# A change to a kernel

A Trainium2 kernel in raw Bass. Each change is traced through the code before it is run; then its result is given, and at the end why.

## The inputs

From the reference program:

~~~python
D_MODEL = 1024
BATCH = 1
SEQ = 256
DEPTH = 2
HEAD_DIM = 64
D_MIX = D_MODEL
RWKV_HEADS = (3 * D_MIX) // (8 * HEAD_DIM)
D_RWKV = RWKV_HEADS * HEAD_DIM
ATTN_HEADS = (3 * D_MIX) // (8 * HEAD_DIM)
D_ATTN = ATTN_HEADS * HEAD_DIM
D_CONV = D_MIX - D_RWKV - D_ATTN
DECAY_LORA = 32
ICLR_LORA = 32
GATE_LORA = 64
CONV_WIDTH = 31
DILATED_PATTERNS = ((128, 1), (512, 4), (2048, 16))
ATTN_BLOCK = 128
D_FF = 2816
NORM_EPS = 1e-6
RWKV_GN_EPS = 64e-5
CONV_LN_EPS = 1e-5
D_SHIFT = 3 * D_RWKV + DECAY_LORA + ICLR_LORA + GATE_LORA
D_IN = D_SHIFT + 3 * D_ATTN + 2 * D_CONV
DEPTH_2 = 1
D_MIX_2 = D_MODEL
ATTN_WIDTH = D_MIX_2 // 2
CONV_WIDTH_2 = D_MIX_2 // 4
POOL_WIDTH = D_MIX_2 - ATTN_WIDTH - CONV_WIDTH_2
N_ATTN_HEADS = ATTN_WIDTH // HEAD_DIM
POOL_WINDOWS = (2, 4, 8, 16)
N_POOL_GROUPS = len(POOL_WINDOWS)
POOL_GROUP = POOL_WIDTH // N_POOL_GROUPS
CONV_K = 3
MOBA_BLOCK = 256
MOBA_TOP_K = 3
NUM_BUCKETS = 32
MAX_DISTANCE = 1024
LN_EPS = 1e-5
NEG_INF = -1e30
def setup_inputs(seed=0):
    out = dict(first_inputs(seed))
    for name, value in second_inputs(seed + 1).items():
        if name != "x":
            out[name + "_2"] = value
    return out
def setup_inputs(seed=0):
    import zlib
    import numpy as np
    out = dict(_drawn_inputs(seed))
    spreads = {}
    factors = {'rwkv_w2': 4.036,
     'rwkv_k_k': 3.358,
     'rwkv_ln_b': 7.518,
     'attn_q_norm': 5.203,
     'attn_k_norm': 5.025,
     'conv_dw_b': 3.351,
     'conv_ln_b': 7.426,
     'ln1_g_2': 2.835}
    for name, (base, spread) in spreads.items():
        noise = np.random.default_rng([zlib.crc32(name.encode()), seed]).standard_normal(out[name].shape)
        drawn = base * np.exp(spread * noise) if base else spread * noise
        out[name] = __import__('jax').numpy.asarray(drawn.astype(out[name].dtype))
    for name, factor in factors.items():
        out[name] = (out[name] * factor).astype(out[name].dtype)
    return out
~~~

## The kernel

This version passes the check below. Parts that the changes do not touch are left out, as marked.

~~~python
from contextlib import ExitStack
import numpy as np
import concourse.bass as bass
from concourse import mybir
F32 = mybir.dt.float32
F32R = mybir.dt.float32r
ALU = mybir.AluOpType
ACT = mybir.ActivationFunctionType
AX = mybir.AxisListType.X
P = 128
SEQ, D, DEPTH = 256, 1024, 2
NT = SEQ // P
# ... lines 13 to 19 left out
NH1, NH2 = 6, 8
# ... lines 21 to 26 left out
SLOTS = ["gate0", "up0", "down0", "gate1", "up1", "down1"]
# ... lines 28 to 33 left out
assert GROUPS == 11 and NCH == 23 and DEPTH == 2
# ... lines 35 to 37 left out
    rows, at = {}, 0
# ... lines 39 to 46 left out
B_TAP2, B_BIAS, B_CONV, B_POOL, B_ROWS = 0, 44, 88, 94, 96
def constants():
    s = np.arange(P)[:, None]
    t = np.arange(P)[None, :]
    same = lambda n: (s // n == t // n)
    f = lambda m: m.astype(np.float32)
    strict, incl = f((s < t) & same(CHUNK)), f((s <= t) & same(CHUNK))
    parts = {
        "ident": np.eye(P, dtype=np.float32),
# ... lines 56 to 62 left out
        "scan": np.broadcast_to(f(np.arange(SEQ) % CHUNK != 0), (P, SEQ)),
# ... lines 64 to 71 left out
    parts["poolw"] = np.concatenate(
        [np.concatenate([np.broadcast_to(1.0 / np.minimum(pos, w), (64, SEQ)) for w in pair], 0)
         for pair in ((2, 4), (8, 16))], 1)
    at, cols = 0, {}
# ... lines 76 to 84 left out
    hot = np.zeros((33, 384), np.float32)
    hot[bucket, np.arange(384)] = (d >= 0)
    hot[32] = np.where(d < 0, NEG, 0.0)
    heads = f(np.arange(12 * 64)[None, :] // 64 == np.arange(12)[:, None])
    return packed, cols, hot, heads
# ... lines 90 to 114 left out
def build(nc, a, out):
    packed_cols = constants()[1]
    ctx = ExitStack()
    with ctx:
        def sb(name, shape):
            return ctx.enter_context(nc.sbuf_tensor(name, shape, F32))
        loaded = {n: ctx.enter_context(nc.semaphore(f"loaded_{n}")) for n in SLOTS}
        high = {n: ctx.enter_context(nc.semaphore(f"high_{n}")) for n in SLOTS}
        split = {n: ctx.enter_context(nc.semaphore(f"split_{n}")) for n in SLOTS}
        used = {n: ctx.enter_context(nc.semaphore(f"used_{n}")) for n in KINDS}
        arrived = ctx.enter_context(nc.semaphore("arrived"))
        cleared = ctx.enter_context(nc.semaphore("cleared"))
        ident_in = ctx.enter_context(nc.semaphore("ident_in"))
        consts_in = ctx.enter_context(nc.semaphore("consts_in"))
        x_in = ctx.enter_context(nc.semaphore("x_in"))
        rows_in = ctx.enter_context(nc.semaphore("rows_in"))
# ... lines 131 to 136 stand in the diff
        bias_in = ctx.enter_context(nc.semaphore("bias_in"))
        over = ctx.enter_context(nc.semaphore("over"))
        resumed = ctx.enter_context(nc.semaphore("resumed"))
        lora_in = ctx.enter_context(nc.semaphore("lora_in"))
        slot_free = ctx.enter_context(nc.semaphore("slot_free"))
        stored = ctx.enter_context(nc.semaphore("stored"))
        names = """gain_picked gain_psum gain_ready rows_picked params_psum params_ready squares_done rms_root normed turned
            h_high h_low prod_done ff_high mix_high mix_low silu_done ff_ready x_updated  proj_ready dve_link
            act_link pool_link shifted lora_acts lora_mm decay_sig iclr_sig gate_copied cum_ready exps_done
            kk_sq kk_sum kk_root kk_inv kk_spread rw_ready bonus_sq bonus_mm bonus_ready tok_mm tok_copied_a tok_copied_d
            mats_mm mats_ready a_mm d_ready dt_ready inv_seed copy_mm add_mm copy_done add_done
            pav_mm pav_done mat_mm mat_done sa_mm sa_done st_mm st_done cend_ready y_mm y_copied
# ... lines 149 to 155 stand in the diff
        slot = {n: sb(f"w_{n}", [P, 2048]) for n in SLOTS}
        x = sb("x", [P, NT, D])
        proj = sb("proj", [P, NCH, SEQ + 1])
        mix = sb("mix", [P, KC, SEQ])
        cst = sb("cst", [P, list(packed_cols.values())[-1][1]])
        rows = sb("rows", [P, DEPTH, P])
        row_now = sb("row_now", [P, P])
        par = sb("par", [P, P])
        lora_w = sb("lora_w", [P, 384])
        small = sb("small", [P, 96])
        hot = sb("hot", [33, 384])
        heads = sb("heads", [12, 12 * 64])
        work_at = (nc.sbuf_base + 31) // 32 * 32
        work = sb("work", [P, WORK])
        pair_at = (nc.sbuf_base + 31) // 32 * 32
        hT = [ctx.enter_context(nc.sbuf_tensor(f"hT_{n}", [P, KC, SEQ], F32R)) for n in ("hi", "lo")]
# ... lines 172 to 177 left out
        psum = [ctx.enter_context(nc.psum_tensor(f"bank{i}", [P, 512], F32)) for i in range(8)]
        def area(at, *shape):
            n = int(np.prod(shape))
            v = work[:, at:at + n]
            if len(shape) == 2:
                v = v.rearrange("p (a b) -> p a b", a=shape[0])
            if len(shape) == 3:
                v = v.rearrange("p (a b c) -> p a b c", a=shape[0], b=shape[1])
            if len(shape) == 4:
                v = v.rearrange("p (a b c d) -> p a b c d", a=shape[0], b=shape[1], c=shape[2])
            return v, at + n
# ... lines 189 to 191 left out
        ident, pairs, ones = const("ident"), const("pair"), const("ones")
        o_ffn = 14336
        silu, o = area(o_ffn, 2, 512)
        prod, o = area(o, 512)
        taps, o = area(o, 2, 2, 512)
        hN, _ = area(o_ffn, NT, D)
# ... lines 198 to 229 left out
        logit = spare[:, 24 * P:24 * P + 768].rearrange("p (a b) -> p a b", a=2)
        probT, _ = area(6 * SEQ, 2, 384)
        o = o_chain
        pav, o = area(o, NT, 384)
        mat_, o = area(o, NT, 384)
        satok, o = area(o, NT, 384)
        ysb, o = area(o, 3, SEQ)
        assert o <= o_chain + 2 * 12 * P
        nine = lambda at: spare[:, at:at + 9 * P].rearrange("p (a b c) -> p a b c", a=3, b=3)
        state = nine(0)
        cend = nine(9 * P)
        ysq, o = area(12288, 3, SEQ)
        gninv = area(o, SEQ)[0][0:6, :]
        par2, o = area(o_ffn + 3584, 4, 44)
        par2c, o = area(o, 8)
        tap_now, o = area(o, 2, 4, 2, 2)
# ... lines 246 to 252 stand in the diff
        wpool, o = area(20184, 2, P)
        assert o <= WORK
        avtok2, o = area(4096, NT, 512)
        logit2, o = area(o, 2, 384)
        probT2, o = area(o, 2, 384)
        cz, o = area(o, 2, SEQ)
        pl, o = area(o, 2, 2, SEQ)
        assert o <= 8192
        rstd = small[:, 0:8]
        eps = {n: small[:, 8 + i:9 + i] for i, n in enumerate(("norm", "gn", "ln", "kk"))}
        amax, anmax, asum, arec = (small[:, 12 + 16 * i:28 + 16 * i].rearrange("p (h t) -> p h t", t=NT)
                                   for i in range(4))
        unused = small[:, 92:93]
        lnbias = small[:, 93:95]
        lnstat = small[:, 76:88].rearrange("p (a b) -> p a b", a=2)
# ... lines 268 to 273 stand in the diff
        class Chain:
            def __init__(self, eng, sem):
                self.eng, self.sem, self.n = eng, sem, 0
            def __call__(self, ins):
                self.n += 1
                ins.then_inc(self.sem, 1)
                self.eng.wait_ge(self.sem, self.n)
        class Uses:
            def __init__(self, layer, per_layer):
                self.base = lambda n: layer * per_layer[n]
                self.n = dict.fromkeys(SLOTS + KINDS, 0)
            def now(self, name, more=0):
                return self.base(name) + (more + self.n[name] + 1)
            def ffn(self):
                for n in SLOTS:
                    self.n[n] += 6 if n.endswith("0") else 5
# ... lines 290 to 300 left out
        def act_high(act, uses, sl, more=0, more_kind=0, kind=None):
# ... lines 302 to 304 left out
            act.activation(staged[kind][0][:, :], slot[sl][:, :], ACT.Copy).then_inc(high[sl], 1)
        def dve_low(dve, uses, sl, more=0, kind=None):
            kind = kind or sl[:-1]
            dve.wait_ge(high[sl], uses.now(sl, more))
            dve.tensor_tensor(staged[kind][1][:, :], slot[sl][:, :], staged[kind][0][:, :].bitcast(F32),
                              ALU.subtract).then_inc(split[sl], 1)
        def tile_ready(pe, uses, sl, more=0):
            pe.wait_ge(split[sl], uses.now(sl, more) + 1)
# ... lines 313 to 319 left out
        def fill(sp, uses, name, src, more=0):
            n = uses.now(name, more)
            sp.wait_ge(split[name], n)
            sp.sem_inc(slot_free, 1)
            width = src.shape[2]
            dst = slot[name][:, :].rearrange("p (c n) -> p c n", n=width)
            sp.dma_start(dst, src).then_inc(loaded[name], 16)
# ... lines 327 to 330 left out
        def sp_ffn(sp, uses, l, wg, g0, wu, u0, wd):
            def gu(g, par_, more=0):
                fill(sp, uses, f"gate{par_}", columns(wg, l, g * 256 + g0), more)
                fill(sp, uses, f"up{par_}", columns(wu, l, g * 256 + u0), more)
            def dn(g, par_, more=0):
                fill(sp, uses, f"down{par_}", krows(wd, l, g * 256), more)
# ... lines 337 to 339 left out
            with sp.Fori(0, LOOPS) as it:
# ... lines 341 to 348 left out
        def sp_proj(sp, uses, l, w, per, starts):
            with sp.Fori(0, 2) as it:
                for j in range(per):
                    fill(sp, uses, PROJ_SLOTS[j], columns(w, l, starts(it, j) * P), it)
            uses.each(PROJ_SLOTS[:per], 2)
        def sp_out(sp, uses, l, w, slots, pairs_):
            for sl, pair in zip(slots, pairs_):
                fill(sp, uses, sl, krows(w, l, pair * 256))
# ... lines 357 to 481 left out
        def pe_turn(pe, n, src, ready, count=None):
            for c in range(KC):
                for t in range(NT):
# ... lines 485 to 487 left out
                    mm = pe.transpose(psum[4 + c // 2][:, at:at + P], src[:, t, c * P:(c + 1) * P], ident)
                if c % 2 == 1:
                    mm.then_inc(S["turned"], 1)
        def act_turned(act, n, gain):
            for c in range(KC):
# ... lines 493 to 495 left out
                act.activation(hT[0][:, c, :], src, ACT.Copy, scale=col(gain, c) if gain else 1.0)\
# ... lines 497 to 555 left out
        def act_mixed(act, lo, hi):
            act.activation(hT[0][:, lo:hi, :], mix[:, lo:hi, :], ACT.Copy).then_inc(S["mix_high"], 1)
# ... lines 558 to 562 left out
        class PeAttention:
# ... lines 564 to 574 left out
            def turn(self, h):
# ... lines 576 to 579 left out
                for i in range(3):
                    mm = pe.transpose(psum[self.b_turn[h % n]][:, i * P:(i + 1) * P],
                                      self.logit[:, h % 2, i * P:(i + 1) * P], ident)
# ... lines 583 to 619 left out
        def act_attention(act, nh, logit_, probT_, banks, to, beside=lambda h: None):
# ... lines 621 to 626 left out
            def copy(h):
# ... lines 628 to 630 left out
                act.activation(probT_[:, h % 2, :], psum[b_turn[h % len(b_turn)]][:, 0:384], ACT.Copy)\
                   .then_inc(S["pt_done"], 1)
            def out_(pair):
                act.wait_ge(S["av_mm"], 2 * pair + 2)
                act.activation(mix[:, to + pair, :], psum[b_value[pair % len(b_value)]][:, 0:SEQ], ACT.Copy)\
# ... lines 636 to 653 left out
            flat = src.rearrange("p a b -> p (a b)")
            pe.matmul(psum[first][:, :], mat, flat[:, 0:512], start=True, stop=True)
            return pe.matmul(psum[first + 1][:, 0:SEQ], mat, flat[:, 512:768], start=True, stop=True)
        TOK = [(w, t) for w in range(5) for t in range(NT)]
        TOK_BANK = [6, 2, 3, 7, 0, 1, 6, 2, 3, 7]
        BANKS1 = ((4, 5), (6,), (7,))
        BANKS2 = ((0, 1), (2,), (3,))
        def spread_heads(pe, n, banks, src):
            for c in range(n // 2):
                mm = pe.matmul(psum[banks[c // 2]][:, (c % 2) * SEQ:(c % 2 + 1) * SEQ],
                               heads[0:n, c * P:(c + 1) * P], src,
                               start=True, stop=True)
            return mm
        def sum_heads(pe, n, bank, src):
            for c in range(n // 2):
                mm = pe.matmul(psum[bank][0:n, 0:SEQ], const("pick")[:, 10 - 2 * c:10 - 2 * c + n], src[:, c, :],
# ... lines 670 to 676 stand in the diff
                if first == 4:
                    pe.wait_ge(S["kk_sq"], 1)
                    sum_heads(pe, 6, 6, tmp).then_inc(S["kk_sum"], 1)
                    pe.wait_ge(S["qk_sq"], 1)
                    sum_heads(pe, 12, 7, qsq).then_inc(S["qk_sum"], 1)
                for c in range(3):
                    b, cols_ = bank_pair(c)
                    rhs = src[lo:hi, :] if src is not None else sh[lo:hi, LORA, :]
                    mm = pe.matmul(psum[first + b][:, cols_], lora_w[lo:hi, c * P:(c + 1) * P], rhs,
                                   start=True, stop=True)
                mm.then_inc(S["lora_mm"], 1)
            pe.wait_ge(S["kk_inv"], 1)
            pe.wait_ge(S["iclr_sig"], 3)
            spread_heads(pe, 6, (2, 3), kkinv).then_inc(S["kk_spread"], 1)
            pe.wait_ge(S["qk_inv"], 1)
            pe.wait_ge(S["decay_sig"], 3)
            spread_heads(pe, 12, (7, 0, 1), qkinv).then_inc(S["qk_spread"], 1)
            pe.wait_ge(S["rw_ready"], 1)
            for n, (w, t) in enumerate(TOK):
# ... lines 696 to 702 left out
                for c in range(3):
# ... lines 704 to 709 left out
                    mm = pe.transpose(psum[TOK_BANK[n]][:, c * P:(c + 1) * P], src, ident)
# ... lines 711 to 717 left out
            for p in range(12):
# ... lines 719 to 733 left out
                if p % 4 == 3:
# ... lines 735 to 738 left out
                    for i in range(4):
                        mm = pe.transpose(psum[3][:, i * P:(i + 1) * P], mats[:, 4 * b + i, 0, :], ident)
                    mm.then_inc(S["a_mm"], 1)
            attention.value(NH1 - 1)
            for step, b, kind, n, dst, lhs, rhs, needs, _ in CHAIN:
# ... lines 744 to 757 left out
                for i in range(4):
                    at, q = slice(i * P, (i + 1) * P), 4 * b + i
                    if rhs is None:
                        src = mats[:, q, 0, :] if lhs == "AT" else chain[lhs][:, q, :]
                        mm = pe.transpose(bank[:, at], src, ident)
# ... lines 763 to 836 left out
                    values_of(1)
            pe.wait_ge(S["sa_done"], 4)
            for c in range(3):
                y_of(1, c).then_inc(S["y_mm"], 1)
            pe.wait_ge(S["cl_root"], 1)
            for c in range(3):
                pe.wait_ge(S["y_copied"], c + 1)
                pe.matmul(psum[3 + c][:, 0:SEQ], pairs, ysb[:, c, :], start=True, stop=True).then_inc(S["gn_mean"], 1)
            pe.wait_ge(S["gn_sq"], 3)
            sum_heads(pe, 6, 0, ysq).then_inc(S["gn_var"], 1)
            def ready(k):
                if k == 1:
                    pe.wait_ge(S["gn_inv"], 1)
                    spread_heads(pe, 6, (1, 2), gninv).then_inc(S["gn_spread"], 1)
                pe.wait_ge(S["mix_low"], (1, 1, 2, 4)[k])
            for k in range(4):
# ... lines 853 to 858 stand in the diff
            act.activation(lact[64:128, :], sh[64:128, LORA, :], ACT.Sigmoid).then_inc(S["lora_acts"], 1)
            act.activation(lact[0:32, :], sh[0:32, LORA, :], ACT.Tanh).then_inc(S["lora_acts"], 1)
            act.wait_ge(S["shifted"], 4)
            for c in range(3):
                ins = act.activation(tmp[:, c, :], sh[:, K + c, :], ACT.Square, scale=col("rwkv_k_k", c))
            ins.then_inc(S["kk_sq"], 1)
            act.activation(qsq, proj[:, AQ:AQ + 6, 1:], ACT.Square).then_inc(S["qk_sq"], 1)
            act.wait_ge(S["lora_mm"], 2)
            for c in range(3):
                b, cols_ = bank_pair(c)
                act.activation(ld[:, c, :], psum[b][:, cols_], ACT.Sigmoid, bias=col("rwkv_w0", c))\
                   .then_inc(S["decay_sig"], 1)
                act.activation(iclr[:, c, :], psum[2 + b][:, cols_], ACT.Sigmoid, bias=col("rwkv_a0", c))\
                   .then_inc(S["iclr_sig"], 1)
            act.wait_ge(S["kk_sum"], 1)
            act.activation(kkinv, psum[6][0:6, 0:SEQ], ACT.Sqrt, bias=eps["kk"][0:6, :]).then_inc(S["kk_root"], 1)
# ... lines 875 to 878 left out
            for v, at in three(4):
                act.activation(gate[:, at, :], v, ACT.Copy).then_inc(S["gate_copied"], 1)
# ... lines 881 to 885 left out
            for n in range(0, 10, 2):
# ... lines 887 to 889 left out
                act.activation(dst, psum[TOK_BANK[n]][:, 0:384], ACT.Copy).then_inc(S["tok_copied_a"], 1)
            act_attention(act, NH1, logit, probT, BANKS1, 3)
            for step, b, kind, n, dst, *_ in CHAIN:
                if kind == "copy":
                    act.wait_ge(S["copy_mm"], n + 1)
                    act.activation(chain[dst][:, 4 * b:4 * b + 4, :],
                                   psum[n % 4][:, :].rearrange("p (a b) -> p a b", a=4), ACT.Copy)\
                       .then_inc(S["copy_done"], 1)
            for t in range(NT):
                act.wait_ge(S["pav_mm"], t + 1)
                act.activation(pav[:, t, :], psum[t][:, 0:384], ACT.Copy).then_inc(S["pav_done"], 1)
            for t in range(NT):
                act.wait_ge(S["mat_mm"], t + 1)
                act.activation(mat_[:, t, :], psum[2 + t][:, 0:384], ACT.Copy).then_inc(S["mat_done"], 1)
            for ch in range(4):
                t, rows_ = ch // 2, slice(64 * (ch % 2), 64 * (ch % 2) + 64)
                act.wait_ge(S["sa_mm"], ch + 1)
                act.activation(satok[rows_, t, :], psum[4 + t][rows_, 0:384], ACT.Copy).then_inc(S["sa_done"], 1)
# ... lines 908 to 911 left out
            for c in range(3):
                act.wait_ge(S["y_mm"], c + 1)
                act.activation(ysb[:, c, :], psum[c][:, 0:SEQ], ACT.Copy).then_inc(S["y_copied"], 1)
            act.wait_ge(S["cl_ready"], 1)
            for c in range(2):
                act.activation(mix[:, 6 + c, :], mix[:, 6 + c, :], ACT.Silu, bias=col("conv_ln_b", c),
                               scale=col("conv_ln_w", c)).then_inc(S["mixc_ready"], 1)
            act.wait_ge(S["mixc_ready"], 2)
            act_mixed(act, 3, KC)
            act_high(act, uses, OUT_SLOTS[0])
            act.wait_ge(S["gn_var"], 1)
            act.activation(gninv, psum[0][0:6, 0:SEQ], ACT.Sqrt, bias=eps["gn"][0:6, :], scale=1.0 / 64)\
               .then_inc(S["gn_root"], 1)
            act_high(act, uses, OUT_SLOTS[1])
            for i, c in enumerate((2, 1, 0)):
                act.wait_ge(S["mixr_ready"], i + 1)
                act_mixed(act, c, c + 1)
            act_high(act, uses, OUT_SLOTS[2])
            act_high(act, uses, OUT_SLOTS[3], 0, 1)
# ... lines 931 to 937 stand in the diff
                for c in range(lo, hi):
                    dve.scalar_tensor_tensor(sh[:, c, :], sh[:, c, :], col("shift_mu", c), proj[:, c, 1:], mult, add)\
                       .then_inc(S["shifted"], 1)
            dve.wait_ge(S["shifted"], 10)
            for c in range(3):
                ins = dve.tensor_scalar(kk[:, c, :], sh[:, K + c, :], col("rwkv_k_k", c), None, mult)
            dve.wait_ge(S["decay_sig"], 3)
            for c in range(3):
                ins = dve.tensor_tensor_scan(cum[:, c, :], const("scan"), ld[:, c, :], 0.0, mult, add)
            ins.then_inc(S["cum_ready"], 1)
            dve.wait_ge(S["cum_ready"], 1)
            dve.tensor_tensor(ld, cum, ld, sub).then_inc(S["cum_ready"], 1)
            dve.wait_ge(S["kk_root"], 1)
            dve.reciprocal(kkinv, kkinv).then_inc(S["kk_inv"], 1)
            dve.wait_ge(S["iclr_sig"], 3)
            for c in range(3):
# ... lines 954 to 990 left out
            blk = const("blk16").unsqueeze(1).broadcast_to([P, 4, P])
# ... lines 992 to 1015 left out
            dve.tensor_tensor(chain["INV"], chain["DT"], ident.unsqueeze(1).broadcast_to([P, 12, P]), add)\
               .then_inc(S["inv_seed"], 1)
            for step, b, kind, n, dst, _, _, _, before in CHAIN:
                if kind == "add":
# ... lines 1020 to 1028 left out
                    else:
                        if before[0] == "copy":
                            dve.wait_ge(S["copy_done"], before[1] + 1)
                        blk = const("blk32" if dst == "D" else "blk64").unsqueeze(1).broadcast_to([P, 4, P])
# ... lines 1033 to 1041 left out
            for c in range(3):
                dve.wait_ge(S["add_done"], ADDS)
                end = ec[:, :, (c + 1) * CHUNK - 1:(c + 1) * CHUNK].broadcast_to([P, 3, P])
                dve.tensor_tensor(cend[:, c], end, pairs.unsqueeze(1).broadcast_to([P, 3, P]), mult)\
# ... lines 1046 to 1133 left out
        N_ROW_DMAS = len(ROW_SOURCES) - 1 + DEPTH + 4
        def load_rows(eng):
            n = 0
            for at, src in ROW_SOURCES:
                if src is None:
                    for l in range(DEPTH):
                        eng.dma_start(rows[at:at + 2 * CONV_W, l, :],
                                      a["conv_dw_w"][l].rearrange("j (c p) -> (j c) p", p=P)).then_inc(rows_in, 16)
                        n += 1
                else:
                    eng.dma_start(rows[at:at + src.shape[0], :, :], src).then_inc(rows_in, 16)
                    n += 1
            for name in ("attn_q_norm", "attn_k_norm"):
                for half_ in range(2):
                    eng.dma_start(rows[ROWS[name]:ROWS[name] + 1, :, half_ * 64:half_ * 64 + 64],
                                  a[name].rearrange("(o l) k -> o l k", o=1)).then_inc(rows_in, 16)
                    n += 1
            assert n == N_ROW_DMAS
        def load_loras(eng, l):
            for name, lo, hi in LORAS:
                eng.dma_start(lora_w[lo:hi, :], a[name][bass.ds(l, 1)].rearrange("a k n -> (a k) n"))\
                   .then_inc(lora_in, 16)
        def layer_over(eng, l):
# ... lines 1157 to 1163 stand in the diff
            for dst, src in ((rows2[0:88, 0, :], w3[0, 0:2].rearrange("j (c p) -> (j c) p", p=P)),
# ... lines 1165 to 1172 stand in the diff
            for g in range(4):
                lo = 64 * (g % 2)
                act.dma_start(wpool[lo:lo + 64, g // 2, lo:lo + 64], a["w_pool_2"][0, g]).then_inc(wpool_in, 16)
        def load_ln(eng, g, b):
            for i, n in enumerate((g, b)):
                eng.dma_start(ln_gb[:, i, :], a[n].broadcast_to([P, D])).then_inc(x_in, 16)
# ... lines 1179 to 1193 stand in the diff
                for c in range(4):
                    mm = pe.transpose(psum[6 + t][:, c * P:(c + 1) * P], proj[:, V2 + c, 1 + t * P:1 + (t + 1) * P],
                                      ident)
                mm.then_inc(S["tok_mm"], 1)
            pe.wait_ge(S["tok_copied_a"], 2)
            attention = PeAttention(pe, Q2, K2, avtok2, logit2, probT2, BANKS2)
            attention.score(0)
            attention.score(1)
            def ready(k):
                pe.wait_ge(S["mix_low"], k + 1)
            beside = {4: (0, 0), 5: (0, 1), 6: (1, 0), 7: (1, 1)}
            for h in range(NH2):
                if h + 2 < NH2:
                    attention.score(h + 2)
                attention.turn(h)
                if h:
                    attention.value(h - 1)
                if h in beside:
                    k, j = beside[h]
                    pe_out(pe, uses, k, ready, OUT2_SLOTS, OUT2_PAIRS, (j,))
            attention.value(NH2 - 1)
            pe.wait_ge(S["pool_ready"], 1)
            pe.wait_ge(wpool_in, 16 * 4)
            for c in range(2):
                mm = pe.matmul(psum[c][:, 0:SEQ], wpool[:, c, :], pl[:, 0, c, :], start=True, stop=True)
            mm.then_inc(S["pool_mm"], 1)
            for k in (2, 3):
                pe_out(pe, uses, k, ready, OUT2_SLOTS, OUT2_PAIRS)
            uses.each(OUT2_SLOTS)
            pe_turn(pe, 1, x, S["normed"], count=0)
            pe_ffn(pe, uses, 0, 1)
# ... lines 1225 to 1235 stand in the diff
            act_proj(act, uses, 5)
            act_high(act, uses, OUT2_SLOTS[0])
            for t in range(NT):
                act.wait_ge(S["tok_mm"], t + 1)
                act.activation(avtok2[:, t, :], psum[6 + t][:, :], ACT.Copy).then_inc(S["tok_copied_a"], 1)
            act_high(act, uses, OUT2_SLOTS[1])
            def beside(h):
                if h == 3:
                    act.wait_ge(S["mixc_ready"], 1)
                    act_mixed(act, 4, 6)
                if h == 4:
                    act.wait_ge(S["mixa_ready"], 2)
                    act_mixed(act, 0, 2)
                if h == 6:
                    act_high(act, uses, OUT2_SLOTS[2], 0, 1)
            act_attention(act, NH2, logit2, probT2, BANKS2, 0, beside)
            act.wait_ge(S["mixa_ready"], 4)
            act_mixed(act, 2, 4)
            act.wait_ge(S["pool_mm"], 1)
            for c in range(2):
                ins = act.activation(mix[:, 6 + c, :], psum[c][:, 0:SEQ], ACT.Copy, scale=par2c[:, 6 + c:7 + c])
# ... lines 1257 to 1266 left out
            def group(g, par_, more):
# ... lines 1268 to 1271 left out
                act.wait_ge(S["taps_picked"], g + 1)
# ... lines 1273 to 1280 left out
                ins.then_inc(S["taps_act"], 1)
                act.wait_ge(S["taps_done"], g + 1)
# ... lines 1283 to 1294 left out
        def act_ln(act, n):
            act.activation(unused, eps["ln"], ACT.Sqrt)
            for t in range(NT):
                act.wait_ge(S["stats_ready"], NT * n + t + 1)
# ... lines 1299 to 1303 left out
        def dve_ln(dve, n, link):
# ... lines 1305 to 1309 left out
            def stats(t):
# ... lines 1311 to 1313 left out
                dve.bn_aggr(lnvar[:, t, :], lnstat).then_inc(S["stats_ready"], 1)
                dve.wait_ge(S["stats_ready"], NT * n + t + 1)
            def factors(t):
                dve.wait_ge(S["rms_root"], NT * n + t + 1)
                link(dve.reciprocal(rstd[:, 4 + t:5 + t], rstd[:, t:t + 1]))
                dve.scalar_tensor_tensor(lnbias[:, t:t + 1], lnvar[:, t, 0:1], -1.0, rstd[:, 4 + t:5 + t],
                                         ALU.mult, ALU.mult).then_inc(S["ln_factors"], 1)
            residual(0)
            stats(0)
            residual(1)
            factors(0)
            stats(1)
            factors(1)
            dve.wait_ge(x_in, 16 * (1 + 2 * n + 2))
            for t in range(NT):
                dve.wait_ge(S["ln_scaled"], NT * n + t + 1)
                link(dve.tensor_tensor(x[:, t, :], x[:, t, :], ln_gb[:, 0, :], ALU.mult))
                dve.tensor_tensor(x[:, t, :], x[:, t, :], ln_gb[:, 1, :], ALU.add).then_inc(S["normed"], 1)
        def dve_second(dve, uses, link):
# ... lines 1333 to 1339 stand in the diff
            dve_ahead(dve, uses, PROJ_SLOTS[1:2])
            dve_proj(dve, uses, 5, start2)
            dve.wait_ge(bias_in, 16)
            attention = DveAttention(dve, lambda h: bias2[:, h, :], logit2, BANKS2, link)
            dve_low(dve, uses, OUT2_SLOTS[0])
            attention.logits(0)
            for h in range(NH2):
                if h + 1 < NH2:
                    attention.logits(h + 1)
                attention.normalise(h)
                if h == 1:
                    dve_low(dve, uses, OUT2_SLOTS[1])
                if h == 3:
                    dve.wait_ge(S["mix_high"], 1)
                    dve_mixed(dve, 4, 6)
                if h == 5:
# ... lines 1356 to 1370 left out
            def group(g, par_, more):
# ... lines 1372 to 1374 left out
                if later(g):
                    dve.wait_ge(S["taps_act"], g - 1)
                dve.tensor_scalar(tap_now[:, par_], view[:, :, :, bass.ds(g * 2, 2)], 1.0, None,
                                  ALU.mult).then_inc(S["taps_picked"], 1)
                dve.wait_ge(S["taps_picked"], g + 1)
                dve.wait_ge(S["taps_act"], g + 1)
                for lag in (1, 2):
                    for q, bank in enumerate((psum[2 + par_], psum[par_])):
                        for j in range(2):
                            to = taps[:, par_, q, j * SEQ + lag:(j + 1) * SEQ]
                            ins = dve.scalar_tensor_tensor(to, bank[:, j * SEQ:(j + 1) * SEQ - lag],
                                                           tap_now[:, par_, 2 - lag, q, j:j + 1], to,
                                                           ALU.mult, ALU.add)
                    ins.then_inc(S["lag_done" if lag == 1 else "taps_done"], 1)
                    if lag == 1:
                        dve.wait_ge(S["lag_done"], g + 1)
                dve.wait_ge(S["silu_done"], g + 1)
                dve_hidden(dve, taps[:, par_, 0, :], par_, g, 0, uses)
                dve_low(dve, uses, f"down{par_}", more, "gate" if final(g) else "down")
            over_groups(dve, group)
            uses.ffn()
            products_done(dve, uses, "gate", -1)
            dve_ln(dve, 1, link)
# ... lines 1398 to 1404 stand in the diff
            for c in range(2):
                ins = pool.tensor_scalar(mix[:, 4 + c, :], cz[:, c, :], par2c[:, 4 + c:5 + c], None, mult)
            link(ins)
            part = proj[:, CC2:CC2 + 2, 1:]
            for lag in (1, 2):
                for c in range(2):
                    i = 2 * (2 - lag) + c
                    ins = pool.tensor_scalar(part[:, c, lag:], cz[:, c, 0:SEQ - lag], par2c[:, i:i + 1], None, mult)
                link(ins)
                link(pool.tensor_tensor(mix[:, 4:6, lag:], mix[:, 4:6, lag:], part[:, :, lag:], add))
            pool.tensor_tensor(mix[:, 4:6, :], mix[:, 4:6, :], proj[:, CB2:CB2 + 2, 1:], mult)\
                .then_inc(S["mixc_ready"], 1)
            p_ = proj[:, PI2:PI2 + 2, 1:]
            u, v = pl[:, 0], pl[:, 1]
            link(pool.tensor_copy(u, p_))
            link(pool.tensor_tensor(u[:, :, 1:], u[:, :, 1:], p_[:, :, 0:SEQ - 1], add))
            link(pool.tensor_copy(v, u))
            link(pool.tensor_tensor(v[64:P, 0, 2:], v[64:P, 0, 2:], u[64:P, 0, 0:SEQ - 2], add))
            link(pool.tensor_tensor(v[:, 1, 2:], v[:, 1, 2:], u[:, 1, 0:SEQ - 2], add))
            link(pool.tensor_copy(u, v))
            link(pool.tensor_tensor(u[:, 1, 4:], u[:, 1, 4:], v[:, 1, 0:SEQ - 4], add))
            link(pool.tensor_copy(v, u))
            link(pool.tensor_tensor(v[64:P, 1, 8:], v[64:P, 1, 8:], u[64:P, 1, 0:SEQ - 8], add))
            link(pool.tensor_tensor(v, v, const("poolw").rearrange("p (a b) -> p a b", a=2), mult))
            pool.tensor_tensor(u, v, p_, ALU.subtract).then_inc(S["pool_ready"], 1)
        @block.sync
        def _(sp):
            sp.dma_start(x[:, :, :], a["x"][0].rearrange("(t p) n -> p t n", p=P)).then_inc(x_in, 16)
            with sp.Fori(0, DEPTH) as l:
                uses = Uses(l, PER_LAYER)
                sp_ffn(sp, uses, l, a["ffn1_w_gate"], 0, a["ffn1_w_up"], 0, a["ffn1_w_down"])
                load_loras(sp, l)
                sp_proj(sp, uses, l, a["w_in"], 6, start1)
                sp_out(sp, uses, l, a["w_out"], OUT_SLOTS, OUT_PAIRS)
# ... lines 1439 to 1445 stand in the diff
            sp_ffn(sp, uses, 0, a["w_up_2"], DFF, a["w_up_2"], 0, a["w_down_2"])
        @block.gpsimd
        def _(pool):
# ... lines 1449 to 1454 stand in the diff
                pool_mixer(pool, Chain(pool, S["pool_link"]))
                pool.drain()
                pool.wait_ge(arrived, l * 3 + 3)
                pool.sem_inc(over, 1)
                pool.sem_clear(layer_sems)
                pool.sem_inc(cleared, 1)
            pool_second(pool, Chain(pool, S["pool_link"]))
        @block.scalar
# ... lines 1463 to 1470 stand in the diff
                uses = Uses(l, PER_LAYER)
                act_norm(act, 0)
                act_ahead(act, uses, ("gate0",))
                act.wait_ge(S["gain_ready"], 1)
                act_turned(act, 0, "norm_ffn1")
                act_ahead(act, uses, ("up0",))
                act_ffn(act, uses, 0)
                act_ahead(act, uses, PROJ_SLOTS[:2])
                act_norm(act, 1)
                act.wait_ge(S["params_ready"], 1)
                act_turned(act, 1, "norm_mix")
                act_proj(act, uses, 6)
                act_mixer(act, uses, Chain(act, S["act_link"]))
                act_second_loads(act)
                act_ahead(act, uses)
                act_norm(act, 2)
                act_turned(act, 2, "norm_ffn2")
                act_ffn(act, uses, 1)
                act.wait_ge(second_in, l * (16 * N_SECOND) + 16 * N_SECOND)
                act.sem_inc(loads_seen, 1)
                layer_over(act, l)
            act_second(act, Uses(SECOND, PER_LAYER))
        @block.vector
        def _(dve):
            for n in SLOTS:
# ... lines 1496 to 1501 stand in the diff
                dve_norm(dve, 0, link)
                dve_pick_gain(dve, l)
                dve_ahead(dve, uses, ("gate0",))
                dve_turned(dve, 0, "norm_ffn1")
                dve_ahead(dve, uses, ("up0",))
                dve_ffn(dve, uses, 0)
                dve_pick_rows(dve, l)
                dve_ahead(dve, uses, PROJ_SLOTS[:1])
                dve_residual(dve, uses, 0.5, "gate")
                dve_rows_turned(dve)
                dve_ahead(dve, uses, PROJ_SLOTS[1:2])
                dve_norm(dve, 1, link)
                dve_turned(dve, 1, "norm_mix")
                dve_proj(dve, uses, 6, start1)
                dve.wait_ge(lora_in, l * 48 + 48)
                dve_mixer(dve, uses, link)
                dve_ahead(dve, uses, ("gate0",))
                dve_residual(dve, uses, 1.0, "down")
                dve_ahead(dve, uses, ("up0",))
                dve_norm(dve, 2, link)
                dve_turned(dve, 2, "norm_ffn2")
                dve_ffn(dve, uses, 1)
                dve_residual(dve, uses, 0.5, "gate")
                layer_over(dve, l)
            dve_second(dve, Uses(SECOND, PER_LAYER), Chain(dve, S["dve_link"]))
        @block.tensor
        def _(pe):
# ... lines 1529 to 1534 stand in the diff
                pe.transpose(psum[3][:, 0:8], row_now[0:8, :], ident[0:8, 0:8]).then_inc(S["gain_psum"], 1)
                pe_turn(pe, 0, hN, S["normed"])
                pe_ffn(pe, uses, 0, 0)
                pe.wait_ge(S["rows_picked"], 1)
                pe.transpose(psum[3][:, 0:NROWS], row_now[0:NROWS, :], ident[0:NROWS, 0:NROWS])\
                  .then_inc(S["params_psum"], 1)
                pe_turn(pe, 1, hN, S["normed"])
                pe_proj(pe, uses, 6, 1)
                pe_mixer(pe, uses)
                pe_turn(pe, 2, hN, S["normed"])
                pe_ffn(pe, uses, 1, 2)
                layer_over(pe, l)
            pe_second(pe, Uses(SECOND, PER_LAYER))
INS = ["x", "norm_ffn1", "ffn1_w_gate", "ffn1_w_up", "ffn1_w_down", "norm_mix", "w_in", "shift_mu", "rwkv_w0",
       "rwkv_w2", "rwkv_a0", "rwkv_a2", "rwkv_g2", "rwkv_k_k", "rwkv_k_a", "rwkv_r_k", "rwkv_ln_w", "rwkv_ln_b",
       "attn_q_norm", "attn_k_norm", "conv_dw_w", "conv_dw_b", "conv_ln_w", "conv_ln_b", "w_out", "norm_ffn2",
       "ffn2_w_gate", "ffn2_w_up", "ffn2_w_down", "w_in_2", "conv_w_2", "w_pool_2", "pool_scale_2", "w_out_2",
       "ln1_g_2", "ln1_b_2", "w_up_2", "ffn_conv_w_2", "ffn_conv_b_2", "w_down_2", "ln2_g_2", "ln2_b_2",
       "rel_bias_2"]
def kernel(**inputs):
# ... lines 1555 to 1557 left out
    packed, _, hot, heads = constants()
    arrays = {f"in_{n}_dram": np.ascontiguousarray(inputs[n]) for n in INS}
    arrays["in_consts_dram"] = packed
    arrays["in_hot_dram"] = hot
    arrays["in_heads_dram"] = heads
    args = {n: nc.dram_tensor(f"in_{n}_dram", arrays[f"in_{n}_dram"].shape, F32, kind="ExternalInput").ap()
            for n in INS + ["consts", "hot", "heads"]}
# ... lines 1565 to 1568 left out
~~~

## The check

Each version is built for the chip and then run in the instruction-level simulator with its race detector on. The run must end, and the outputs must be finite and agree with the reference within bounds. A version can fail by a data race, a semaphore race, a deadlock, NaN or inf, wrong values, a read of memory that it has not written, or a refusal by the build. The simulator fills memory that was never written with NaN and refuses most reads of bytes that still belong to an earlier tile.

## Change 1, to the kernel above

~~~diff
--- before.py
+++ after.py
@@ -131,6 +131,12 @@
         loads_seen = ctx.enter_context(nc.semaphore("loads_seen"))
         wpool_in = ctx.enter_context(nc.semaphore("wpool_in"))
         second_in = ctx.enter_context(nc.semaphore("second_in"))
+        tab_in = ctx.enter_context(nc.semaphore("tab_in"))
+        tab_ones = ctx.enter_context(nc.semaphore("tab_ones"))
+        tab_psum = ctx.enter_context(nc.semaphore("tab_psum"))
+        tab_turned = ctx.enter_context(nc.semaphore("tab_turned"))
+        biasrow_mm = ctx.enter_context(nc.semaphore("biasrow_mm"))
+        spread_ready = ctx.enter_context(nc.semaphore("spread_ready"))
         gain_in = ctx.enter_context(nc.semaphore("gain_in"))
         setup_done = ctx.enter_context(nc.semaphore("setup_done"))
         spread_out = ctx.enter_context(nc.semaphore("spread_out"))
@@ -149,7 +155,7 @@
             gn_mean gn_sq gn_var gn_root gn_inv gn_spread mixr_ready ln_factors ln_scaled
             qk_sq qk_sum qk_root qk_inv qk_spread qk_ready score_mm biased maxed exp_done p_ready pt_mm pt_done av_mm mixa_ready
             conv_sig conv_z conv_acc cl_mean cl_sq cl_var cl_root cl_ready mixc_ready
-            biasrow_mm spread_ready pool_ready pool_mm taps_act taps_picked lag_done taps_done stats_ready""".split()
+            pool_ready pool_mm taps_act taps_picked lag_done taps_done stats_ready""".split()
         S = {n: ctx.enter_context(nc.semaphore(n)) for n in names}
         layer_sems = range(S[names[0]].num, S[names[-1]].num + 1)
         assert [S[n].num for n in names] == list(layer_sems)
@@ -246,7 +252,7 @@
         ln_gb, o = area(o, 2, D)
         assert o <= WORK, o
         bias2, o = area(12288, NH2, 2 * P)
-        spread = area(o_ffn, 384)[0][0:NH2, :]
+        spread = hot[0:NH2, :]
         rows2, o = area(o_ffn + 3072, 2, P)
         tab, o = area(o, 64)
         assert o <= o_ffn + 3584
@@ -268,6 +274,10 @@
         lnvar = small[:, 88:92].rearrange("p (a b) -> p a b", a=2)
         block = ctx.enter_context(nc.Block())
         scratch = nc.dram_tensor("bias_scratch", [P, NH2, 384], F32)
+        def act_bias_out(act):
+            act.wait_ge(spread_ready, 1)
+            act.dma_start(scratch.ap().rearrange("p h x -> h p x"), spread.unsqueeze(1).broadcast_to([NH2, P, 384]))\
+               .then_inc(spread_out, 16)
         def col(name, i=0):
             c = ROWS[name] + i
             return par[:, c:c + 1]
@@ -670,7 +680,7 @@
                                start=(c == 0), stop=(c == n // 2 - 1))
             return mm
         def pe_mixer(pe, uses):
-            pe.wait_ge(consts_in, 48)
+            pe.wait_ge(consts_in, 32)
             pe.wait_ge(S["proj_ready"], 12)
             pe.wait_ge(S["lora_acts"], 2)
             for lo, hi, first, src in ((0, 32, 0, lact), (32, 64, 2, None), (64, 128, 4, lact)):
@@ -853,6 +863,7 @@
                 pe_out(pe, uses, k, ready, OUT_SLOTS, OUT_PAIRS)
             uses.each(OUT_SLOTS)
         def act_mixer(act, uses, link):
+            act_bias_out(act)
             act.wait_ge(S["proj_ready"], 12)
             act.activation(proj[:, CG:CG + 2, 1:], proj[:, CG:CG + 2, 1:], ACT.Sigmoid).then_inc(S["conv_sig"], 1)
             act.wait_ge(S["shifted"], 1)
@@ -931,7 +942,7 @@
             uses.each(OUT_SLOTS)
         def dve_mixer(dve, uses, link):
             mult, add, sub = ALU.mult, ALU.add, ALU.subtract
-            dve.wait_ge(consts_in, 48)
+            dve.wait_ge(consts_in, 32)
             dve.wait_ge(S["proj_ready"], 12)
             for lo, hi in ((LORA, LORA + 1), (K, K + 3), (R, R + 3), (V, V + 3)):
                 link(dve.tensor_tensor(sh[:, lo:hi, :], proj[:, lo:hi, 0:SEQ], proj[:, lo:hi, 1:], sub))
@@ -1157,7 +1168,7 @@
             eng.drain().then_inc(arrived, 1)
             eng.wait_ge(cleared, l + 1)
             eng.sem_inc(resumed, 1)
-        N_SECOND = 6
+        N_SECOND = 5
         SECOND = DEPTH
         def act_second_loads(act):
             w3, b1_, cw, ps = a["ffn_conv_w_2"], a["ffn_conv_b_2"], a["conv_w_2"], a["pool_scale_2"]
@@ -1165,8 +1176,7 @@
                              (rows2[0:44, 1, :], w3[0, 2].rearrange("(c p) -> c p", p=P)),
                              (rows2[44:88, 1, :], b1_[0].rearrange("(c p) -> c p", p=P)),
                              (rows2[88:94, 1, :], cw[0].rearrange("j (c p) -> (j c) p", p=P)),
-                             (rows2[94:96, 1, :], ps[0].rearrange("(c p) -> c p", p=P)),
-                             (tab[0:NH2, 32:64], a["rel_bias_2"])):
+                             (rows2[94:96, 1, :], ps[0].rearrange("(c p) -> c p", p=P))):
                 act.dma_start(dst, src).then_inc(second_in, 16)
         def act_wpool_load(act):
             act.wait_ge(S["pool_link"], 1)
@@ -1179,15 +1189,10 @@
         def pe_second(pe, uses):
             pe.wait_ge(second_in, 16 * N_SECOND * DEPTH)
             pe.transpose(psum[0][:, 0:88], rows2[0:88, 0, :], ident[0:88, 0:88])
-            pe.transpose(psum[0][:, 128:128 + B_ROWS], rows2[0:B_ROWS, 1, :], ident[0:B_ROWS, 0:B_ROWS])
-            pe.transpose(psum[0][0:32, 256:256 + NH2], tab[0:NH2, 32:64], ident[0:NH2, 0:NH2])\
+            pe.transpose(psum[0][:, 128:128 + B_ROWS], rows2[0:B_ROWS, 1, :], ident[0:B_ROWS, 0:B_ROWS])\
               .then_inc(S["params_psum"], 1)
             pe_turn(pe, 0, x, None)
             pe.wait_ge(S["params_ready"], 1)
-            pe.wait_ge(S["pool_link"], 2)
-            pe.matmul(psum[1][0:NH2, 0:384], tab[0:33, 0:NH2], hot[:, :], start=True, stop=True)\
-              .then_inc(S["biasrow_mm"], 1)
-            pe.wait_ge(S["spread_ready"], 1)
             pe_proj(pe, uses, 5, 0)
             pe.wait_ge(S["proj_ready"], 10)
             for t in range(NT):
@@ -1225,11 +1230,6 @@
         def act_second(act, uses):
             act_ahead(act, uses, PROJ_SLOTS[:1])
             act_turned(act, 0, None)
-            act.wait_ge(S["biasrow_mm"], 1)
-            act.activation(spread, psum[1][0:NH2, 0:384], ACT.Copy).then_inc(S["spread_ready"], 1)
-            act.wait_ge(S["spread_ready"], 1)
-            act.dma_start(scratch.ap().rearrange("p h x -> h p x"), spread.unsqueeze(1).broadcast_to([NH2, P, 384]))\
-               .then_inc(spread_out, 16)
             act_ahead(act, uses, PROJ_SLOTS[1:2])
             act_wpool_load(act)
             load_ln(act, "ln1_g_2", "ln1_b_2")
@@ -1333,7 +1333,6 @@
             dve.wait_ge(S["params_psum"], 1)
             dve.tensor_copy(par2[:, 0:2, :].rearrange("p a b -> p (a b)"), psum[0][:, 0:88])
             dve.tensor_copy(par2[:, 2:4, :].rearrange("p a b -> p (a b)"), psum[0][:, 128:216])
-            dve.tensor_copy(tab[0:32, 0:NH2], psum[0][0:32, 256:256 + NH2])
             dve.tensor_copy(par2c, psum[0][:, 216:224]).then_inc(S["params_ready"], 1)
             dve_ahead(dve, uses, PROJ_SLOTS[:1])
             dve_turned(dve, 0, None)
@@ -1398,7 +1397,6 @@
         def pool_second(pool, link):
             mult, add = ALU.mult, ALU.add
             link(pool.memset(wpool, 0.0))
-            link(pool.memset(tab[32:33, 0:NH2], 1.0))
             pool.wait_ge(S["proj_ready"], 10)
             pool.wait_ge(S["params_ready"], 1)
             link(pool.tensor_tensor(cz, proj[:, CC2:CC2 + 2, 1:], proj[:, CX2:CX2 + 2, 1:], mult))
@@ -1439,7 +1437,7 @@
                 sp_ffn(sp, uses, l, a["ffn2_w_gate"], 0, a["ffn2_w_up"], 0, a["ffn2_w_down"])
             uses = Uses(SECOND, PER_LAYER)
             sp_proj(sp, uses, 0, a["w_in_2"], 5, start2)
-            sp.wait_ge(spread_out, 16)
+            sp.wait_ge(spread_out, 16 * DEPTH)
             pitch = NH2 * 384
             sp.dma_start(bias2, bass.AP(scratch, P - 1, [[pitch - 1, P], [384, NH2], [1, 2 * P]])).then_inc(bias_in, 16)
             sp_out(sp, uses, 0, a["w_out_2"], OUT2_SLOTS, OUT2_PAIRS)
@@ -1449,6 +1447,8 @@
             for n, v in (("norm", NORM_EPS), ("gn", GN_EPS), ("ln", LN_EPS), ("kk", 1e-12)):
                 pool.memset(eps[n], v)
             pool.memset(proj[:, :, 0:1], 0.0).then_inc(setup_done, 1)
+            pool.wait_ge(setup_done, 1)
+            pool.memset(tab[32:33, 0:NH2], 1.0).then_inc(tab_ones, 1)
             load_rows(pool)
             with pool.Fori(0, DEPTH) as l:
                 pool.wait_ge(S["params_ready"], 1)
@@ -1463,8 +1463,9 @@
         def _(act):
             act.dma_start(cst[:, 0:P], a["consts"][:, 0:P]).then_inc(ident_in, 16)
             act.dma_start(rows[0:8, :, :], a["norm_ffn1"].rearrange("l (r p) -> r l p", p=P)).then_inc(gain_in, 16)
+            act.dma_start(tab[0:NH2, 32:64], a["rel_bias_2"]).then_inc(tab_in, 16)
+            act.dma_start(hot[:, :], a["hot"]).then_inc(tab_in, 16)
             act.dma_start(cst[:, P:], a["consts"][:, P:]).then_inc(consts_in, 16)
-            act.dma_start(hot[:, :], a["hot"]).then_inc(consts_in, 16)
             act.dma_start(heads[:, :], a["heads"]).then_inc(consts_in, 16)
             act.wait_ge(setup_done, 1)
             with act.Fori(0, DEPTH) as l:
@@ -1496,6 +1497,10 @@
                 dve.sem_inc(split[n], 1)
             dve.wait_ge(setup_done, 1)
             dve.wait_ge(gain_in, 16)
+            dve.wait_ge(tab_psum, 1)
+            dve.tensor_copy(tab[0:32, 0:NH2], psum[0][0:32, 256:256 + NH2]).then_inc(tab_turned, 1)
+            dve.wait_ge(biasrow_mm, 1)
+            dve.tensor_copy(spread, psum[1][0:NH2, 0:384]).then_inc(spread_ready, 1)
             with dve.Fori(0, DEPTH) as l:
                 uses = Uses(l, PER_LAYER)
                 link = Chain(dve, S["dve_link"])
@@ -1529,6 +1534,11 @@
             for n in KINDS:
                 pe.sem_inc(used[n], 1)
             pe.wait_ge(ident_in, 16)
+            pe.wait_ge(tab_in, 32)
+            pe.transpose(psum[0][0:32, 256:256 + NH2], tab[0:NH2, 32:64], ident[0:NH2, 0:NH2]).then_inc(tab_psum, 1)
+            pe.wait_ge(tab_turned, 1)
+            pe.wait_ge(tab_ones, 1)
+            pe.matmul(psum[1][0:NH2, 0:384], tab[0:33, 0:NH2], hot[:, :], start=True, stop=True).then_inc(biasrow_mm, 1)
             with pe.Fori(0, DEPTH) as l:
                 uses = Uses(l, PER_LAYER)
                 pe.wait_ge(S["gain_picked"], 1)
~~~

### Trace

1. The hunks, in order.
- Six standalone semaphores are added: `tab_in`, `tab_ones`, `tab_psum`, `tab_turned`, `biasrow_mm`, `spread_ready`. The last two leave the `names` list that `layer_sems` covers.
- `spread` moves from work column 14336 to `hot[0:8, :]`.
- `act_bias_out` is new: it waits for `spread_ready` and sends one DMA into DRAM `scratch`, raising `spread_out` by 16.
- `pe_mixer` and `dve_mixer` wait for `consts_in` 32 instead of 48.
- `act_mixer` starts with `act_bias_out(act)`.
- `N_SECOND` goes from 6 to 5, and the `tab` load leaves `act_second_loads`.
- `pe_second`, `act_second`, `dve_second` and `pool_second` lose the table transpose, the copy, the memset, the matmul and the old spread DMA.
- SP waits for `spread_out` 32.
- The preambles of Pool, ACT, DVE and PE gain the table work, using banks 0 and 1.

2. Counts. The ACT preamble raises `consts_in` twice (cst tail and heads), which is 32 and matches both new waits. `tab_in` gets two increments of 16 (`tab` and `hot`), and PE waits for 32, the full total, so neither load can be missed. `act_second_loads` now lists rows2 0:88 and, in half 1, 0:44, 44:88, 88:94 and 94:96. That is five DMAs, 80 per layer and 160 at `pe_second`, which agrees with `16 * N_SECOND * DEPTH`. Whether an omitted line waits for `consts_in` 48 cannot be seen.

3. Does the preamble chain deadlock? PE waits `ident_in`, then `tab_in` 32, and transposes into `psum[0][0:32, 256:264]`, raising `tab_psum`. DVE waits `tab_psum` and copies to `tab[0:32, 0:8]`, raising `tab_turned`. Pool waits its own `setup_done` 1, writes `tab[32:33, 0:8]` and raises `tab_ones`. PE waits both and multiplies into bank 1. DVE waits `biasrow_mm` and copies to `spread`. Each increment comes before the wait that needs it, and none depends on the layer loop. The ACT loads are issued before its own `setup_done` wait. No cycle is found.

4. Are the operands legal and written? The transpose takes 8 partitions by 32 columns, with an 8x8 identity, to 32 partitions by 8 columns. The matmul contracts 33 rows: 0..31 from DVE, row 32 from Pool, and `hot` from its DMA. All are waited for. Pool touches only SBUF, and DVE takes one PSUM input. `tab` occupies columns 17664 to 17728 (14336 + 3072 + 256). `hN` ends at 16384, silu and prod end at 15872, and `taps` reaches 17920 only in the second part. PE has finished with `tab` before it can feed the first layer's work.

5. Is overwriting `hot` with `spread` a hazard? `dve.wait_ge(biasrow_mm, 1)` stands before `tensor_copy(spread, ...)`, and that increment is attached to the matmul, the last printed reader of the original `hot`. The write after read is ordered. ACT waits for `spread_ready` 1 before its DMA reads the rows. Since this semaphore is now outside `layer_sems`, the value survives the layer clear and the wait in layer 1 also passes.

6. Could banks 0 and 1 collide with the loop? DVE reads bank 1 before entering the loop and later raises `gain_picked`. PE waits for `gain_picked` at loop entry. The Trainium skill says that VectorE's queue is strict FIFO, so the copy comes before that signal. This closes.

7. Removed waits. `pe_second` loses the waits for `pool_link` 2 and `spread_ready`; the former guarded the ones row and the latter guarded bank 1. The ones row and the matmul into bank 1 are gone from that stage. `act_wpool_load` still waits for `pool_link` 1, raised by the wpool memset, which remains first. `params_ready` still guards bank 0.

8. Is bias2 written too early? It occupies 12288 to 14336 and overlaps `ysq`. `spread_out` reaches 32 already in layer 1's mixer, so that wait no longer holds SP until the second part. Before it stands `sp_proj(sp, uses, 0, a["w_in_2"], 5, start2)`. Its second trip fills the first projection slot only after `split` counts the first trip's DVE use, inside `dve_second`. DVE gets there after its layer 1 `layer_over`, which needs `cleared` and so every arrival. The mixer's readers are finished by then.

9. `act_bias_out` over the trips. Trip l=0: the wait passes, then a DMA writes all of `scratch`, with `spread_out` going to 16. Trip l=1: the same wait passes at once, and a second DMA writes exactly the same DRAM bytes, with `spread_out` going to 32. Does anything order the first write before the second? Printed waits for `spread_out`: only SP's wait for 32, after both. ACT waits for `second_in` and passes `layer_over` between the trips; neither names `spread_out`. `drain` covers the engine, not this DMA's completion by any printed line.

10. Does queue order close it? Both DMAs go out from ACT. The Trainium skill's DMA page states that two DMAs through the same engine and queue are not ordered, and that completion is not FIFO per issuing engine; the completion semaphore is the ordering available. The long layer between them makes an actual overlap improbable, and the values written are equal, so numbers would stay right. One indirect argument exists: a semaphore increment is a strongly ordered write after earlier writes on that SDMA engine. The 8-row spread DMA would use engines 0 to 7, and the 88-row `second_in` load uses 11 engines, so its full count implies on silicon that the earlier writes landed. That is an effect of engine shares, not a wait for the first DMA's semaphore. A detector that follows semaphore edges would still see two unordered writes.

11. SP's read of `scratch` waits for 32, the full count of both DMAs, so the read is ordered after both. An intermediate value of `spread_out` is never waited for, so no ambiguous wait arises.

12. Weighing: the preamble chain, counts, banks and bias2 timing close. The remaining fault is the write of `scratch` in layer 1 over the unawaited write of layer 0, a pair present on every schedule. It is expected to be reported as a data race, with substantial doubt because the same-queue issue and the later `second_in` wait may be accepted as an order.

Verdict before the run: it fails with a data race (chance of passing: 46 in 100).

### Result

The version passed the check. It also gave the right result on a Trainium2 chip.

## Why change 1 passed

A near version failed with a data race:

~~~text
RaceCondition: Serialization hazard (Pool instruction with Q7 core 2 writing SBUF partitions 32-47 then Pool instruction with Q7 core 0 writing SBUF partitions 32-47): the earlier instruction is Pool instruction #9 and engine Pool is only synchronized with Pool instructions through #4 when the current instruction issues; two Q7 cores both reading, or both writing, the same 16 SBUF partitions at the same time can corrupt data and hang the Pool engine (seen on trn2 hardware). Make the Pool engine wait for the earlier instruction's completion before it issues the current one.
Earlier instruction:
[cut]
~~~

From that version to this one:

~~~diff
--- before.py
+++ after.py
@@ -1448,4 +1448,5 @@
                 pool.memset(eps[n], v)
             pool.memset(proj[:, :, 0:1], 0.0).then_inc(setup_done, 1)
+            pool.wait_ge(setup_done, 1)
             pool.memset(tab[32:33, 0:NH2], 1.0).then_inc(tab_ones, 1)
             load_rows(pool)
~~~

The place that could most easily have broken is Pool's preamble. `pool.memset(proj[:, :, 0:1], 0.0).then_inc(setup_done, 1)` writes from partition 0 on 128 partitions. The new `pool.memset(tab[32:33, 0:NH2], 1.0).then_inc(tab_ones, 1)` starts at partition 32. The two touch different bytes, but not different partitions.

The deciding rule comes from the message: two Q7 cores both writing the same 16 SBUF partitions at once can corrupt data and hang the engine, seen on trn2. Cores are counted from an operand's start partition, so partitions 32-47 belong to core 2 in the memset from 0 and to core 0 in the memset from 32. The Trainium skill's GPSIMD page adds that consecutive Pool instructions are no barrier between cores.

`pool.wait_ge(setup_done, 1)` keeps it right. `setup_done` is raised by the `proj` memset itself, so its value 1 means that memset is complete before the `tab` memset issues. The near version differs only by lacking that line. Its message names core 2, then core 0, both writing partitions 32-47, with Pool synchronized only through #4 while the earlier instruction is #9; that is likely the `proj` memset.

The passing version also gave the right result on a chip; the near version on a chip is not run.

The trace in hindsight. Step 12 went wrong, resting on steps 9 and 10. It called the two DMAs into `scratch` unordered and a fault "present on every schedule"; the run reported no race. The passing version still contains both DMAs. The run does not say which order the checker accepts. Step 10 itself named a candidate, the `second_in` wait between the trips, then set it aside by assuming how the detector counts.

Step 9's "`drain` covers the engine, not this DMA's completion by any printed line" was likewise an assumption. Its statement that both writes carry equal bytes holds.

No step visited Pool's core overlap. Step 3 read "Pool waits its own `setup_done` 1" only as a deadlock question, and step 4 checked who writes row 32, not which cores. A Pool engine waiting on its own memset, directly before a memset starting at 32, was the printed sign of what the line protects. Step 12 omitted it when listing what closes.

To carry over. When a change adds a Pool instruction whose operand starts at another partition than the preceding one's, check for a wait on the earlier instruction's completion, even where the bytes are disjoint.
